# A change to a kernel

A Trainium2 kernel in Tile for eight cores. Each change is traced through the code before it is run; then its result is given, and at the end why.

## The inputs

From the reference program:

~~~python
D_MODEL = 2048
BATCH = 1
SEQ = 256
DEPTH = 1
N_MIXERS = 3
N_HEADS = 16
HEAD_DIM = D_MODEL // N_HEADS
D_FF = 4 * D_MODEL
CONV_WIDTH = 31
MOBA_BLOCK = 256
MOBA_TOPK = 3
MOBA_Q_CHUNK = 16
FOX_Q_BLOCK = 128
NORM_EPS = 1e-6
NEG_INF = -1e30
LAYER_MIXERS = tuple(i % N_MIXERS for i in range(DEPTH))
N_CONV = LAYER_MIXERS.count(0)
N_MOBA = LAYER_MIXERS.count(1)
N_FOX = LAYER_MIXERS.count(2)
kernel_name = 'hybrid_conv_moba_fox_decoder'
_drawn_inputs = setup_float32
def setup_float32(seed: int = 0) -> dict:
    key = jax.random.key(0)
    ks = iter(jax.random.split(key, 32))
    d = D_MODEL
    sd = d ** -0.5
    return {
        'x': _normal(next(ks), (BATCH, SEQ, d), 1.0),
        'c': _normal(next(ks), (BATCH, d), 1.0),
        'norm1_g': 1.0 + _normal(next(ks), (DEPTH, d), 0.02),
        'norm2_g': 1.0 + _normal(next(ks), (DEPTH, d), 0.02),
        'mod_w': _normal(next(ks), (DEPTH, d, 6 * d), 0.5 * sd),
        'mod_b': _normal(next(ks), (DEPTH, 6 * d), 0.02),
        'mlp_w1': _normal(next(ks), (DEPTH, d, D_FF), sd),
        'mlp_w2': _normal(next(ks), (DEPTH, D_FF, d), D_FF ** -0.5),
        'conv_w_in': _normal(next(ks), (N_CONV, d, 2 * d), sd),
        'conv_b_in': _normal(next(ks), (N_CONV, 2 * d), 0.02),
        'conv_dw_w': _normal(next(ks), (N_CONV, CONV_WIDTH, d), CONV_WIDTH ** -0.5),
        'conv_dw_b': _normal(next(ks), (N_CONV, d), 0.02),
        'conv_ln_g': 1.0 + _normal(next(ks), (N_CONV, d), 0.02),
        'conv_ln_b': _normal(next(ks), (N_CONV, d), 0.02),
        'conv_w_out': _normal(next(ks), (N_CONV, d, d), sd),
        'conv_b_out': _normal(next(ks), (N_CONV, d), 0.02),
        'moba_w_qkv': _normal(next(ks), (N_MOBA, d, 3 * d), sd),
        'moba_q_g': 1.0 + _normal(next(ks), (N_MOBA, HEAD_DIM), 0.02),
        'moba_k_g': 1.0 + _normal(next(ks), (N_MOBA, HEAD_DIM), 0.02),
        'moba_w_o': _normal(next(ks), (N_MOBA, d, d), sd),
        'fox_w_in': _normal(next(ks), (N_FOX, d, 4 * d + N_HEADS), sd),
        'fox_b_f': 2.0 + _normal(next(ks), (N_FOX, N_HEADS), 0.5),
        'fox_q_g': 1.0 + _normal(next(ks), (N_FOX, HEAD_DIM), 0.02),
        'fox_k_g': 1.0 + _normal(next(ks), (N_FOX, HEAD_DIM), 0.02),
        'fox_w_o': _normal(next(ks), (N_FOX, d, d), sd),
    }
def setup_float32(seed=0):
    import zlib
    import numpy as np
    out = dict(_drawn_inputs(seed))
    spreads = {}
    factors = {'norm1_g': 4.607,
     'norm2_g': 3.335,
     'conv_b_in': 4.783,
     'conv_ln_g': 4.246,
     'conv_ln_b': 4.767,
     'conv_b_out': 2.942,
     'conv_dw_b': 7.004}
    for name, (base, spread) in spreads.items():
        noise = np.random.default_rng([zlib.crc32(name.encode()), seed]).standard_normal(out[name].shape)
        drawn = base * np.exp(spread * noise) if base else spread * noise
        out[name] = jnp.asarray(drawn.astype(out[name].dtype))
    for name, factor in factors.items():
        out[name] = (out[name] * factor).astype(out[name].dtype)
    return out
def setup_inputs():
    return {k: jnp.asarray(v).astype(jnp.bfloat16) for k, v in setup_float32(0).items()}
~~~

## The kernel

This version passes the check below.

~~~python
from concourse import mybir
import concourse.bass as bass
from concourse.masks import make_identity
BF = mybir.dt.bfloat16
F32 = mybir.dt.float32
AF = mybir.ActivationFunctionType
OP = mybir.AluOpType
AX = mybir.AxisListType
GROUPS = [list(range(8))]
ALL = ("core_a", "core_b", "hbm")
TAPS = 31
EPS = 1e-6
R_DW, R_BIN, R_MODB, R_N1, R_N2, R_DWB, R_LNG, R_LNB, R_BOUT, NROWS = 0, 31, 33, 39, 40, 41, 42, 43, 44, 45
def input_shard_spec():
    return {
        "x": (None, None, ALL),
        "norm1_g": (None, ALL),
        "norm2_g": (None, ALL),
        "conv_dw_w": (None, None, ALL),
        "conv_dw_b": (None, ALL),
        "conv_ln_g": (None, ALL),
        "conv_ln_b": (None, ALL),
        "conv_b_out": (None, ALL),
        "conv_w_out": (None, None, ALL),
        "mlp_w1": (None, None, ALL),
        "mlp_w2": (None, ALL, None),
    }
def sync_dep(tc, frm, to, reason):
    tc.add_manual_dep(
        frm.ins, to.ins.name,
        mybir.DependencyInfo(mybir.DependencyClass.Sync, mybir.DependencyReason.DATA),
        reason=reason,
    )
def kernel(tc, ins, outs):
    ET = mybir.EngineType
    with (
        tc.sbuf_pool(name="wts", bufs=1) as wp,
        tc.sbuf_pool(name="act", bufs=1) as ap,
        tc.sbuf_pool(name="tmp", bufs=2) as tp,
        tc.psum_pool(name="acc", bufs=6) as accp,
        tc.psum_pool(name="misc", bufs=2) as mp,
        tc.manual_schedule(engines={ET.PE, ET.Activation, ET.DVE, ET.Pool, ET.SP}),
    ):
        build(tc, ins, outs[0], wp, ap, tp, accp, mp)
def build(tc, ins, out, wp, ap, tp, accp, mp):
    nc = tc.nc
    V, A, T, P, S = nc.vector, nc.scalar, nc.tensor, nc.gpsimd, nc.sync
    if True:
        def acc(name, dt=F32, cols=512):
            return accp.tile([128, cols], dt, tag="acc", name=name)
        def misc(name, dt=F32, cols=512):
            return mp.tile([128, cols], dt, tag="misc", name=name)
        def small(name, n=2):
            return ap.tile([128, n], F32, name=name)
        x_own = ap.tile([128, 2, 256], BF, name="x_own")
        c_row = ap.tile([16, 128], BF, name="c_row")
        crow = ap.tile([33, 256], BF, name="crow")
        crow1 = ap.tile([7, 256], BF, name="crow1")
        crow2 = ap.tile([5, 256], BF, name="crow2")
        w_out = wp.tile([128, 16, 256], BF, name="w_out")
        wo = ins["conv_w_out"][0].rearrange("(k p) n -> p k n", p=128)
        P.dma_start(out=w_out[:, 0:2, :], in_=wo[:, 0:2, :])
        A.dma_start(out=x_own[:], in_=ins["x"][0].rearrange("(b p) d -> p b d", p=128))
        dummy = small("dummy", 1)
        V.memset(dummy[:], 0.0)
        A.activation(dummy[:], dummy[:], AF.Silu)
        A.dma_start(out=c_row[:], in_=ins["c"][0].rearrange("(k p) -> k p", p=128))
        pid = S.partition_id()
        ident = ap.tile([128, 128], BF, name="ident")
        make_identity(nc, ident[:])
        zero16 = ap.tile([128, 256], BF, name="zero16")
        V.memset(zero16[:], 0.0)
        cpad = ap.tile([128, 16, 32], BF, name="cpad")
        V.memset(cpad[:], 0.0)
        eps_c = small("eps_c", 1)
        V.memset(eps_c[:], EPS)
        ones_c = ap.tile([128, 1], BF, name="ones_c")
        V.memset(ones_c[:], 1.0 / 2048)
        ones16 = ap.tile([128, 256], BF, name="ones16")
        V.memset(ones16[:], 1.0)
        one16 = ap.tile([128, 1], BF, name="one16")
        V.memset(one16[:], 1.0)
        u_pad = ap.tile([128, 2, 288], BF, name="u_pad")
        V.memset(u_pad[:], 0.0)
        hs = ap.tile([128, 2, 258], BF, name="hs")
        V.memset(hs[:, :, 257:258], 0.0)
        shpad = ap.tile([128, 16, 32], BF, name="shpad")
        V.memset(shpad[:], 0.0)
        identf = ap.tile([128, 128], F32, name="identf")
        V.tensor_copy(identf[:], ident[:])
        id32 = ap.tile([128, 32], BF, name="id32")
        with nc.allow_low_precision("a 0/1 pattern"):
            V.tensor_reduce(id32[:], ident[:].rearrange("p (j c) -> p c j", j=4), AX.X, OP.add)
        sel = ap.tile([128, 4, 32], BF, name="sel")
        V.tensor_copy(sel[:], ident[:].rearrange("p (g c) -> p g c", g=4))
        modSC = wp.tile([128, 16, 256], BF, tag="ma", name="modSC")
        modSH = wp.tile([128, 16, 256], BF, tag="mb", name="modSH")
        w_in = wp.tile([128, 16, 2, 256], BF, tag="w16", name="w_in")
        modG1 = wp.tile([128, 16, 256], BF, name="modG1")
        w1 = wp.tile([128, 16, 1024], BF, name="w1")
        mw = ins["mod_w"][0].rearrange("(k p) n -> p k n", p=128)
        loads = []
        def load(dst, src, gate=None, limit=1536):
            d = S.dma_start(out=dst, in_=src)
            n = 2
            for e in dst.shape:
                n *= e
            tot = n
            for dd, m in reversed(loads):
                tot += m
                if tot > limit * 1024:
                    sync_dep(tc, d, dd, "throttle")
                    break
            if gate is not None:
                sync_dep(tc, d, gate, "exchange first")
            loads.append((d, n))
            return d
        def load_mod(dst, chunk, gate=None):
            for q in range(2):
                load(dst[:, 8 * q:8 * q + 8, :], mw[:, 8 * q:8 * q + 8, bass.ds(pid * 256 + 2048 * chunk, 256)],
                     gate if q == 0 else None)
        wi = ins["conv_w_in"][0].rearrange("(k p) (h n) -> p k h n", p=128, h=2)
        def load_win(k0, k1, gate=None):
            for h in range(2):
                load(w_in[:, k0:k1, h, :], wi[:, k0:k1, h, bass.ds(pid * 256, 256)], gate)
                gate = None
        w1r = ins["mlp_w1"][0].rearrange("(k p) n -> p k n", p=128)
        w1v = w1r.rearrange("p (r i) n -> p i r n", i=2)
        w1t = w1.rearrange("p (r i) n -> p i r n", i=2)
        w2r = ins["mlp_w2"][0].rearrange("(k p) n -> p k n", p=128)
        load_mod(modSC, 1)
        S.dma_start(out=crow1[0:6, :],
                    in_=ins["mod_b"][0].rearrange("(j d) -> j d", j=6)[:, bass.ds(pid * 256, 256)])
        S.dma_start(out=crow1[6:7, :], in_=ins["norm1_g"][:, :])
        load_win(0, 2)
        S.dma_start(out=crow[R_DW:R_DW + 31, :], in_=ins["conv_dw_w"][0])
        S.dma_start(out=crow[R_BIN:R_BIN + 2, :],
                    in_=ins["conv_b_in"][0].rearrange("(j d) -> j d", j=2)[:, bass.ds(pid * 256, 256)])
        ex = ap.tile([128, 4096], BF, name="ex")
        xT_all = ex.rearrange("p (r j t) -> p r j t", r=8, j=2)
        v_all = ex.rearrange("p (j r t) -> p j r t", r=8, j=2)
        o_all = ex.rearrange("p (q r t) -> p q r t", r=8, q=2)
        sx_all = ap.tile([128, 8, 2], F32, name="sx_all")
        m_all = ap.tile([128, 8, 2], F32, name="m_all")
        sh_all = ap.tile([128, 8, 2], F32, name="sh_all")
        ln_all = ap.tile([128, 8, 4], F32, name="ln_all")
        h_all = ap.tile([128, 2, 8, 258], BF, name="h_all")
        s2_all = ap.tile([128, 8, 2], F32, name="s2_all")
        recv = ap.tile([128, 8, 256], BF, name="recv")
        recv1 = ap.tile([128, 2048], BF, name="recv1")
        with tc.collective(
            replica_groups=GROUPS, sems=25,
            shared_outs=[ex[:], sx_all[:], m_all[:], sh_all[:], ln_all[:], h_all[:], s2_all[:], recv[:], recv1[:]],
        ) as cc:
            sems = list(cc.sems)
            def gather(dst, src, pattern="R p f -> S p R f"):
                sem = sems.pop(0)
                n = cc.remote_dma_broadcast_einops(dst, src, remote_sem=sem, repeat=pattern)
                cc.wait_inc(sem, n, acquire=[dst])
            def warm(n, pool=misc):
                ps = pool("warm")
                for _ in range(n):
                    T.matmul(ps[:, 0:256], lhsT=zero16[:, 0:128], rhs=zero16[:], start=True, stop=True)
            def mv_part(ps, w, n, lhs, ks):
                for k in ks:
                    g = k % 4
                    op = T.matmul(ps[32 * g:32 * g + 32, 0:n], lhsT=lhs[:, k, :], rhs=w[:, k, 0:n],
                                  start=(k < 4), stop=(k >= 12), tile_position=(0, 32 * g))
                return op
            rows_op = [None]
            def mv_rows(ps, n, name):
                rows = tp.tile([128, 256], BF, tag="mrows3", name="mr_" + name, bufs=3)
                rows_op[0] = A.copy(rows[:, 0:n], ps[:, 0:n])
                return rows
            def mv_cols(rows, n, name, pool=misc):
                cp = pool("mc_" + name)
                for b in range(n // 128):
                    T.matmul(cp[:, b:b + 1], lhsT=rows[:, 128 * b:128 * b + 128], rhs=one16[:], start=True, stop=True)
                return cp
            def row_bcast(ps, col0, col):
                T.transpose(ps[:, col0:col0 + 128], col.to_broadcast([128, 128]), identf[:])
            def rstd_cols(dst, mean_sq, name):
                t = small("rt_" + name)
                A.activation(t[:], mean_sq, AF.Sqrt, bias=eps_c[:])
                V.reciprocal(dst, t[:])
            warm(8)
            sx = small("sx")
            junk = ap.tile([128, 256], F32, name="junk")
            for b in range(2):
                A.activation(junk[:], x_own[:, b, :], AF.Square, scale=2048 ** -0.5, accum_out=sx[:, b:b + 1])
            gather(sx_all[:], sx[:])
            xT = ap.tile([128, 2, 256], BF, name="xT")
            xps = misc("xps", BF, 1024)
            for j in range(2):
                for b in range(2):
                    T.transpose(xps[:, 256 * j + 128 * b:256 * j + 128 * b + 128],
                                x_own[:, b, 128 * j:128 * j + 128], ident[:])
            cps = misc("cps", BF, 1024)
            T.transpose(cps[:, 0:16], c_row[:], ident[0:16, 0:16])
            A.activation(cpad[:, :, 0], cps[:, 0:16], AF.Silu)
            A.activation(dummy[:], dummy[:], AF.Sqrt)
            V.tensor_copy(xT[:], xps[:, 0:512].rearrange("p (j t) -> p j t", j=2))
            gather(xT_all[:].rearrange("p r j t -> p r (j t)"), xT[:].rearrange("p j t -> p (j t)"))
            ccol = ap.tile([128, 2, NROWS], F32, name="ccol")
            def con(row, j=None):
                return ccol[:, :, row] if j is None else ccol[:, j, row:row + 1]
            def const_cols(rows, n, r0, name, pool=misc):
                kps = pool("kps_" + name, BF, 1024)
                for j in range(2):
                    T.transpose(kps[:, 64 * j:64 * j + n], rows[:, 128 * j:128 * j + 128], ident[0:n, 0:n])
                V.tensor_copy(ccol[:, :, r0:r0 + n], kps[:, 0:128].rearrange("p (j n) -> p j n", j=2)[:, :, 0:n])
            warm(6)
            ps = misc("mv_sc1")
            mv_part(ps, modSC, 256, cpad, range(8))
            warm(4)
            const_cols(crow1, 7, R_MODB, "1")
            mv_part(ps, modSC, 256, cpad, range(8, 16))
            m1 = small("m1")
            V.tensor_scalar(m1[:], con(R_MODB + 1), 1.0, None, OP.add)
            sc1r = mv_rows(ps, 256, "sc1")
            sxt = small("sxt")
            V.tensor_reduce(sxt[:], sx_all[:].rearrange("p r b -> p b r"), AX.X, OP.add)
            r1 = small("r1")
            rstd_cols(r1[:], sxt[:], "x")
            A.activation(dummy[:], dummy[:], AF.Sigmoid)
            mA = mv_cols(sc1r, 256, "sc1")
            rps = misc("rps")
            for b in range(2):
                row_bcast(rps, 128 * b, r1[:, b:b + 1])
            mcol = small("mcol")
            ma_op = V.tensor_tensor(mcol[:], mA[:, 0:2], m1[:], OP.add)
            V.tensor_tensor(mcol[:], mcol[:], con(R_N1), OP.mult)
            gather(m_all[:], mcol[:])
            rstd1 = ap.tile([128, 256], F32, name="rstd1")
            V.tensor_copy(rstd1[:], rps[:, 0:256])
            load_win(2, 5, ma_op)
            load_win(5, 8)
            shw = mw[:, :, bass.ds(pid * 256, 256)]
            load(modSH[:, 0:8, :], shw[:, 0:8])
            load_win(8, 11)
            load(modSH[:, 8:16, :], shw[:, 8:16])
            load_win(11, 13)
            load_win(13, 16)
            g2bps = acc("g2bps")
            T.matmul(g2bps[:, 0:256], lhsT=ident[0:7, 5:6].to_broadcast([7, 128]), rhs=crow1[:, :],
                     start=True, stop=True)
            warm(8)
            xg = ap.tile([128, 8, 2, 256], BF, name="xg")
            for r in range(8):
                for j in range(2):
                    V.scalar_tensor_tensor(xg[:, r, j, :], xT_all[:, r, j, :], m_all[:, r, j:j + 1], rstd1[:],
                                           OP.mult, OP.mult)
            g2bias = ap.tile([128, 256], F32, name="g2bias")
            V.tensor_scalar(g2bias[:], g2bps[:, 0:256], 1.0, None, OP.add)
            u_ps = {}
            for j in range(2):
                for h in range(2):
                    u_ps[h, j] = acc(f"u{h}{j}")
            def s1(j, h, k):
                return T.matmul(u_ps[h, j][:, 0:256], lhsT=w_in[:, k, h, 128 * j:128 * j + 128],
                         rhs=xg[:, k // 2, k % 2, :], start=(k == 0), stop=(k == 15))
            def s1_k(ks):
                for k in ks:
                    for j in range(2):
                        for h in range(2):
                            op = s1(j, h, k)
                return op
            s1_k(range(5))
            const_cols(crow, 33, R_DW, "0")
            diag = ap.tile([128, 2, 32, 32], BF, name="diag")
            P.memset(diag[:, :, TAPS, :], 0.0)
            for j in range(2):
                P.tensor_tensor(diag[:, j, 0:TAPS], id32[:].unsqueeze(1).to_broadcast([128, TAPS, 32]),
                                ccol[:, j, R_DW:R_DW + TAPS].unsqueeze(2).to_broadcast([128, TAPS, 32]), OP.mult)
            s1_k(range(5, 8))
            ps = misc("mv_sh1")
            mv_part(ps, modSH, 256, cpad, range(8))
            s1_op = s1_k(range(8, 10))
            s1_k(range(10, 11))
            mv_part(ps, modSH, 256, cpad, range(8, 16))
            s1_k(range(11, 12))
            sh1r = mv_rows(ps, 256, "sh1")
            sh_rows = rows_op[0]
            mS = mv_cols(sh1r, 256, "sh1")
            shcol = small("shcol")
            sh_op = V.tensor_tensor(shcol[:], mS[:, 0:2], con(R_MODB + 0), OP.add)
            gather(sh_all[:], shcol[:])
            V.tensor_copy(shpad[:, :, 0], sh_all[:].rearrange("p r j -> p (r j)"))
            s1_k(range(12, 14))
            win_f = w_in[:].rearrange("p k h n -> p k (h n)")
            bps = misc("bps")
            for j in range(2):
                s1(j, 1, 14)
            mv_part(bps, win_f, 512, shpad, range(16))
            brow = tp.tile([128, 512], BF, tag="mrows", name="mr_b")
            bcol = ap.tile([128, 2, 2], F32, name="bcol")
            for h in (1, 0):
                A.copy(brow[:, 256 * h:256 * h + 256], bps[:, 256 * h:256 * h + 256])
            for j in range(2):
                s1(j, 0, 14)
            for h in (1, 0):
                for j in range(2):
                    s1(j, h, 15)
                mB = mv_cols(brow[:, 256 * h:256 * h + 256], 256, f"bias{h}")
                V.tensor_tensor(bcol[:, h, :], mB[:, 0:2], con(R_BIN + h), OP.add)
            load(w_out[:, 2:7, :], wo[:, 2:7, :], s1_op)
            load(w_out[:, 7:11, :], wo[:, 7:11, :], sh_rows)
            load(w_out[:, 11:16, :], wo[:, 11:16, :])
            g1w = mw[:, :, bass.ds(pid * 256 + 2048 * 2, 256)]
            load(modG1[:, 0:8, :], g1w[:, 0:8])
            for r, n in ((R_N2, "norm2_g"), (R_DWB, "conv_dw_b"),
                         (R_LNG, "conv_ln_g"), (R_LNB, "conv_ln_b"), (R_BOUT, "conv_b_out")):
                S.dma_start(out=crow2[r - 40:r - 39, :], in_=ins[n][:, :])
            load(modG1[:, 8:16, :], g1w[:, 8:16])
            modB = [wp.tile([128, 16, 256], BF, tag=("ma", "mb")[q], name=f"modB{q}") for q in range(2)]
            load_mod(modB[0], 4)
            sh2w = mw[:, :, bass.ds(pid * 256 + 2048 * 3, 256)]
            load(modB[1][:, 0:5, :], sh2w[:, 0:5])
            def load_w1(i, r, half=None, gate=None, limit=1536):
                c = slice(0, 1024) if half is None else slice(512 * half, 512 * half + 512)
                return load(w1t[:, i, r, c], w1v[:, i, r, c], gate, limit)
            sg = [ap.tile([128, 256], F32, name=f"sg{j}") for j in range(2)]
            for j in range(2):
                A.activation(sg[j][:], u_ps[1, j][:, 0:256], AF.Sigmoid, bias=bcol[:, 1, j:j + 1])
            A.activation(dummy[:], dummy[:], AF.Sqrt)
            pts = []
            for j in range(2):
                V.scalar_tensor_tensor(u_pad[:, j, 30:286], u_ps[0, j][:, 0:256], bcol[:, 0, j:j + 1], sg[j][:],
                                       OP.add, OP.mult)
                cps = [(misc if j == 1 and i > 1 else acc)(f"cp{j}{i}") for i in range(4)]
                for s in range(8):
                    for i in range(4):
                        T.matmul(cps[i][:, 0:259], lhsT=diag[32 * i:32 * i + 32, j, 4 * s:4 * s + 4, :],
                                 rhs=u_pad[32 * i:32 * i + 32, j, 4 * s:4 * s + 259],
                                 start=(s == 0), stop=(s == 7), tile_position=(32 * i, 0))
                pt = ap.tile([128, 4, 260], BF, name=f"pt{j}")
                pts.append((pt, cps))
            vf = ap.tile([128, 2, 256], F32, name="vf")
            v16 = ap.tile([128, 2, 256], BF, name="v16")
            q16 = ap.tile([128, 2, 256], BF, name="q16")
            st_ps = acc("st_ps")
            def evac_conv(j):
                pt, cps = pts[j]
                for i in range(4):
                    (A.copy if i % 2 == 0 else V.tensor_copy)(pt[:, i, 0:259], cps[i][:, 0:259])
            def combine(j):
                pt = pts[j][0]
                cv = [acc(f"cv{j}{b}") for b in range(2)]
                for b in range(2):
                    for g in range(4):
                        for i in range(4):
                            T.matmul(cv[b][32 * i:32 * i + 32, 0:128], lhsT=sel[:, g, :],
                                     rhs=pt[:, i, g + 128 * b:g + 128 * b + 128],
                                     start=(g == 0), stop=(g == 3), tile_position=(0, 32 * i))
                return cv
            def squares(j, cv):
                if j == 0:
                    for b in range(2):
                        V.tensor_scalar(v16[:, j, 128 * b:128 * b + 128], cv[b][:, 0:128], con(R_DWB, j), None, OP.add)
                        c = 1 - b
                        q_op = A.activation(q16[:, j, 128 * c:128 * c + 128], cv[c][:, 0:128], AF.Square,
                                            bias=con(R_DWB, j))
                    return q_op
                b = slice(0, 128)
                V.tensor_scalar(v16[:, j, b], cv[0][:, 0:128], con(R_DWB, j), None, OP.add)
                V.scalar_tensor_tensor(q16[:, j, b], cv[0][:, 0:128], con(R_DWB, j), v16[:, j, b], OP.add, OP.mult)
                b = slice(128, 256)
                A.activation(q16[:, j, b], cv[1][:, 0:128], AF.Square, bias=con(R_DWB, j))
                q_op = A.activation(v16[:, j, b], cv[1][:, 0:128], AF.Identity, bias=con(R_DWB, j))
                return q_op
            def stats(j):
                for s, b in ((0, 0), (1, 1), (0, 1), (1, 0)) if j == 0 else ((0, 0), (1, 1), (1, 0), (0, 1)):
                    src, cidx = (v16, q16)[s], 2 * s + b
                    T.matmul(st_ps[:, cidx:cidx + 1], lhsT=src[:, j, 128 * b:128 * b + 128], rhs=ones_c[:],
                             start=(j == 0 and cidx == 0), stop=(j == 1), skip_group_check=True)
            evac_conv(0)
            const_cols(crow2, 5, R_N2, "2", acc)
            evac_conv(1)
            cv0 = combine(0)
            squares(0, cv0)
            cv1 = combine(1)
            stats(0)
            q_op = squares(1, cv1)
            stats(1)
            st = small("st", 4)
            V.tensor_copy(st[:], st_ps[:, 0:4])
            gather(ln_all[:], st[:])
            for j, cv in enumerate((cv0, cv1)):
                for b in range(2):
                    A.activation(vf[:, j, 128 * b:128 * b + 128], cv[b][:, 0:128], AF.Identity, bias=con(R_DWB, j))
            for k0, k1 in ((5, 9), (9, 12), (12, 16)):
                load(modB[1][:, k0:k1, :], sh2w[:, k0:k1], q_op if k0 == 5 else None)
            load_w1(0, 0)
            load_w1(0, 1, 0)
            def mod_mm(w, n):
                ps = acc("mv_" + n)
                mv_part(ps, w, 256, cpad, range(16))
                return ps
            g1ps = mod_mm(modG1, "g1")
            g1r = mv_rows(g1ps, 256, "g1")
            sc2ps = mod_mm(modB[0], "sc2")
            sc2r = mv_rows(sc2ps, 256, "sc2")
            lt = small("lt", 4)
            V.tensor_reduce(lt[:], ln_all[:].rearrange("p r b -> p b r"), AX.X, OP.add)
            lps = misc("lps")
            for b in range(2):
                row_bcast(lps, 128 * b, lt[:, b:b + 1])
            var = small("var")
            for b in range(2):
                V.scalar_tensor_tensor(var[:, b:b + 1], lt[:, b:b + 1], lt[:, b:b + 1], lt[:, 2 + b:3 + b],
                                       OP.mult, OP.subtract)
            V.tensor_scalar(var[:], var[:], -1.0, 0.0, OP.mult, OP.max)
            sd = small("sd")
            A.activation(sd[:], var[:], AF.Sqrt, bias=eps_c[:])
            rl = small("rl")
            V.reciprocal(rl[:], sd[:])
            warm(4, acc)
            lps2 = misc("lps2")
            for b in range(2):
                row_bcast(lps2, 128 * b, rl[:, b:b + 1])
            z = [ap.tile([128, 256], F32, name=f"z{j}") for j in range(2)]
            for j in range(2):
                V.tensor_tensor(z[j][:], vf[:, j, :], lps[:, 0:256], OP.subtract)
            vT = ap.tile([128, 2, 256], BF, name="vT")
            halves = [slice(128 * b, 128 * b + 128) for b in range(2)]
            v_ops = []
            for b in range(2):
                t = halves[b]
                for j in range(2):
                    V.scalar_tensor_tensor(z[j][:, t], z[j][:, t], con(R_LNG, j), lps2[:, t], OP.mult, OP.mult)
                    v_ops.append(A.activation(vT[:, j, t], z[j][:, t], AF.Silu, bias=con(R_LNB, j)))
                    gather(v_all[:, j, :, t], vT[:, j, t])
            load_w1(0, 1, 1, v_ops[3], 1024)
            load_w1(0, 2, 0, None, 1024)
            mcs = [mv_cols(r, 256, n, acc) for r, n in ((g1r, "g1"), (sc2r, "sc2"))]
            warm(8, acc)
            sh2ps = mod_mm(modB[1], "sh2")
            sh2r = mv_rows(sh2ps, 256, "sh2")
            warm(4, acc)
            g1p = small("g1p")
            V.scalar_tensor_tensor(g1p[:], mcs[0][:, 0:2], 1.0, con(R_MODB + 2), OP.add, OP.add)
            gb = small("gb")
            V.tensor_tensor(gb[:], g1p[:], con(R_BOUT), OP.mult)
            sc2 = small("sc2")
            V.tensor_tensor(sc2[:], mcs[1][:, 0:2], con(R_MODB + 4), OP.add)
            gs2 = small("gs2")
            V.scalar_tensor_tensor(gs2[:], sc2[:], 1.0, con(R_N2), OP.add, OP.mult)
            gg = small("gg")
            V.tensor_tensor(gg[:], g1p[:], gs2[:], OP.mult)
            xb = ap.tile([128, 2, 256], F32, name="xb")
            xbg = ap.tile([128, 2, 256], F32, name="xbg")
            for i in range(2):
                A.activation(xb[:, i, :], xT[:, i, :], AF.Identity, bias=gb[:, i:i + 1])
                V.tensor_scalar(xbg[:, i, :], xT[:, i, :], gb[:, i:i + 1], gs2[:, i:i + 1], OP.add, OP.mult)
            x1T = ap.tile([128, 2, 256], F32, name="x1T")
            sq = ap.tile([128, 2, 256], BF, name="sq")
            gates = []
            for b in range(2):
                t = halves[b]
                y_ps = [acc(f"y{b}{i}") if b == 0 else misc(f"y{b}{i}") for i in range(2)]
                for i, j in ((0, 0), (1, 0), (0, 1), (1, 1)):
                    if True:
                        for r in range(8):
                            y_op = T.matmul(y_ps[i][:, 0:128], lhsT=w_out[:, 2 * r + j, 128 * i:128 * i + 128],
                                            rhs=v_all[:, j, r, t], start=(j == 0 and r == 0), stop=(j == 1 and r == 7))
                        gates.append(y_op)
                if b == 0:
                    mS2 = mv_cols(sh2r, 256, "sh2", acc)
                for i in range(2):
                    V.scalar_tensor_tensor(hs[:, i, t], y_ps[i][:, 0:128], gg[:, i:i + 1], xbg[:, i, t],
                                           OP.mult, OP.add)
                    c = slice(0, 128) if b == 0 else slice(128, 258)
                    gather(h_all[:, i, :, c], hs[:, i, c])
                for i in range(2):
                    V.scalar_tensor_tensor(x1T[:, i, t], y_ps[i][:, 0:128], g1p[:, i:i + 1], xb[:, i, t],
                                           OP.mult, OP.add)
                    A.activation(sq[:, i, t], x1T[:, i, t], AF.Square)
                if b == 0:
                    V.tensor_tensor(hs[:, :, 256], mS2[:, 0:2], con(R_MODB + 3), OP.add)
            load_w1(0, 2, 1, gates[3], 1024)
            load_w1(0, 3, 0, None, 1024)
            load_w1(0, 3, 1, gates[6], 1024)
            load_w1(0, 4, 0, None, 1024)
            load_w1(0, 4, 1, None, 1024)
            for r in range(5, 8):
                load_w1(0, r, None, None, 1024)
            for r in range(8):
                load_w1(1, r, None, None, 1024)
            w2t = [wp.tile([128, 4, 2048], BF, tag=("w16", "w2b")[q], name=f"w2_{q}") for q in range(2)]
            modG2 = wp.tile([128, 16, 256], BF, tag="ma", name="modG2")
            for f in range(7):
                load(w2t[f // 4][:, f % 4, :], w2r[:, f, :])
            for c in range(0, 2048, 1024):
                load(w2t[1][:, 3, c:c + 1024], w2r[:, 7, c:c + 1024])
            load_mod(modG2, 5)
            u2 = ap.tile([128, 8, 256], BF, name="u2")
            def w1_mm(ps, f, i, r, start, stop, c0=0, c1=257):
                T.matmul(ps[:, c0:c1], lhsT=w1[:, 2 * r + i, 128 * f:128 * f + 128], rhs=h_all[:, i, r, c0:c1],
                         start=start, stop=stop, skip_group_check=True)
            rstd2 = ap.tile([128, 256], F32, name="rstd2")
            def w1_post(ps, f):
                b = tp.tile([128, 1], F32, tag="b1", name="b1")
                z = tp.tile([128, 256], F32, tag="z1", name="z1")
                V.tensor_copy(b[:], ps[:, 256:257])
                V.tensor_tensor(z[:], ps[:, 0:256], rstd2[:], OP.mult)
                V.tensor_scalar(z[:], z[:], b[:], 0.0, OP.add, OP.max)
                A.activation(u2[:, f, :], z[:], AF.Square)
            NF = 7
            early = [(r, f) for r in range(2) for f in range(6)] + [(2, f) for f in range(4)]
            f_ps = [acc(f"f{f}") for f in range(6)]
            x1t = ap.tile([128, 2, 256], F32, name="x1t")
            def x1_rows(b):
                xp = misc("xp")
                for i in range(2):
                    T.transpose(xp[:, 128 * i:128 * i + 128], x1T[:, i, 128 * b:128 * b + 128], identf[:])
                V.tensor_copy(x1t[:, b, :], xp[:, 0:256])
            for c0, c1 in ((0, 128), (128, 257)):
                for r, f in early:
                    w1_mm(f_ps[f], f, 0, r, r == 0 and c0 == 0, False, c0, c1)
                if c0 == 0:
                    x1_rows(0)
                    x1_rows(1)
            s2_ps = misc("s2_ps")
            for i in range(2):
                for b in range(2):
                    T.matmul(s2_ps[:, 2 * i + b:2 * i + b + 1], lhsT=sq[:, i, 128 * b:128 * b + 128], rhs=ones_c[:],
                             start=True, stop=True)
            s2 = small("s2")
            V.tensor_copy(s2[:], s2_ps[:, 0:2])
            V.tensor_tensor(s2[:], s2[:], s2_ps[:, 2:4], OP.add)
            gather(s2_all[:], s2[:])
            f_ps.append(misc("f6"))
            for f in (4, 5):
                w1_mm(f_ps[f], f, 0, 2, False, False)
            for r in range(3):
                w1_mm(f_ps[6], 6, 0, r, r == 0, False)
            def w1_tiles(i, rs):
                for r in rs:
                    for f in range(NF):
                        w1_mm(f_ps[f], f, i, r, False, False)
            w1_tiles(0, range(3, 8))
            w1_tiles(1, range(6))
            s2t = small("s2t")
            V.tensor_reduce(s2t[:], s2_all[:].rearrange("p r b -> p b r"), AX.X, OP.add)
            r2 = small("r2")
            rstd_cols(r2[:], s2t[:], "2")
            r2ps = misc("r2ps")
            for b in range(2):
                row_bcast(r2ps, 128 * b, r2[:, b:b + 1])
            V.tensor_copy(rstd2[:], r2ps[:, 0:256])
            for f in range(NF):
                for r in (6, 7):
                    w1_mm(f_ps[f], f, 1, r, False, r == 7)
                w1_post(f_ps[f], f)
            for f in range(NF, 8):
                ps = acc(f"f{f}")
                for i in range(2):
                    for r in range(8):
                        w1_mm(ps, f, i, r, i == 0 and r == 0, i == 1 and r == 7)
                w1_post(ps, f)
            part0 = ap.tile([128, 8, 256], BF, name="part0")
            part1 = ap.tile([128, 8, 4, 64], BF, name="part1")
            x1c = ap.tile([128, 4, 64], F32, name="x1c")
            for q in range(4):
                for g in range(4):
                    S.dma_start(out=x1c[32 * g:32 * g + 32, q, :],
                                in_=x1t[32 * q:32 * q + 32, 1, 64 * g:64 * g + 64])
            w2v = [w[:].rearrange("p k (s c) -> p k s c", s=8) for w in w2t]
            def b0_mm(ps, g, f):
                T.matmul(ps[:], lhsT=u2[:, f, 0:128], rhs=w2v[f // 4][:, f % 4, 2 * g:2 * g + 2, :],
                         start=(f == 0), stop=(f == 7))
            def q_mm(ps, q, fs, s0=0, ns=8):
                for f in fs:
                    for g in range(4):
                        T.matmul(ps[32 * g:32 * g + 32, 0:64 * ns], lhsT=u2[:, f, 128 + 32 * q:160 + 32 * q],
                                 rhs=w2v[f // 4][:, f % 4, s0:s0 + ns, 64 * g:64 * g + 64],
                                 start=(f == 0), stop=(f == 7), tile_position=(0, 32 * g))
            def q_evac(eng, ps, q, s0=0, ns=8):
                return eng(part1[:, s0:s0 + ns, q, :], ps[:, 0:64 * ns].rearrange("p (s c) -> p s c", c=64))
            def exchange(dst, src):
                sem = sems.pop(0)
                inc = cc.remote_dma_broadcast_einops(dst, src, remote_sem=sem, rearrange="R p S f -> S p R f")
                cc.wait_inc(sem, inc, acquire=[dst])
            def recv_q(q0, nq):
                return recv1[:, 512 * q0:512 * (q0 + nq)].rearrange("p (r f) -> p r f", r=8)
            def send_q(q0, nq):
                exchange(recv_q(q0, nq), part1[:, :, q0:q0 + nq, :].rearrange("p s q c -> p s (q c)"))
            def finish_q(q0, nq, sp=None):
                n = 64 * nq
                if sp is None:
                    sp = acc("sum")
                    for r in range(8):
                        T.matmul(sp[:, 0:n], lhsT=ident[:], rhs=recv_q(q0, nq)[:, r, :], start=(r == 0), stop=(r == 7))
                ft = tp.tile([128, 128], F32, tag="ft1", name="ft1")
                for q in range(nq):
                    c = slice(64 * q, 64 * q + 64)
                    f_op = V.tensor_tensor(ft[:, c], sp[:, c], g2c[:], OP.mult)
                for q in range(nq):
                    c = slice(64 * q, 64 * q + 64)
                    fo = tp.tile([128, 64], BF, tag="fo1", name="fo1", bufs=4)
                    op = V.tensor_tensor(fo[:], ft[:, c], x1c[:, q0 + q, :], OP.add)
                    gather(o_all[32 * (q0 + q):32 * (q0 + q) + 32, 1].rearrange("t r (g c) -> t r g c", g=4),
                           fo[:].rearrange_multi_partition("(g t) c -> g t c", g=4), "R g t c -> S t R g c")
                return f_op
            def store(t0, t1, r0=0, r1=8):
                r = slice(r0, r1)
                return S.dma_start(out=out[0, t0:t1, :].rearrange("p (r c) -> p r c", r=8)[:, r],
                                   in_=o_all[t0 % 128:(t1 - 1) % 128 + 1, t0 // 128, r])
            ps0 = [acc(f"o0{g}") for g in range(4)]
            for f in range(8):
                for g in range(4):
                    b0_mm(ps0[g], g, f)
            for g in range(4):
                (V.tensor_copy if g % 2 == 0 else A.copy)(
                    part0[:, 2 * g:2 * g + 2, :].rearrange("p s c -> p (s c)"), ps0[g][:])
            exchange(recv[:], part0[:])
            sums = [ap.tile([128, 256], F32, name=f"sum{e}") for e in range(3)]
            def sum_add(eng, e, a, b):
                eng.tensor_tensor(sums[e][:], a, b, OP.add)
            sum_add(P, 0, recv[:, 0, :], recv[:, 1, :])
            sum_add(P, 0, sums[0][:], recv[:, 2, :])
            sum_add(V, 1, recv[:, 3, :], recv[:, 4, :])
            sum_add(V, 2, recv[:, 5, :], recv[:, 6, :])
            sum_add(V, 1, sums[1][:], recv[:, 7, :])
            sum_add(V, 2, sums[1][:], sums[2][:])
            ps = [acc(f"o1q{q}") for q in range(2)]
            q_mm(ps[0], 0, range(8))
            gps = misc("mv_g2")
            mv_part(gps, modG2, 256, cpad, range(16))
            g2r = mv_rows(gps, 256, "g2")
            q_mm(ps[1], 1, range(3))
            g2ps = misc("g2ps")
            for g in range(4):
                T.matmul(g2ps[32 * g:32 * g + 32, 0:256], lhsT=ones16[:, 0:32], rhs=g2r[:], start=True, stop=True,
                         tile_position=(0, 32 * g))
            g2b = ap.tile([128, 256], F32, name="g2b")
            V.tensor_tensor(g2b[:], g2ps[:, 0:256], g2bias[:], OP.add)
            sum_add(V, 1, sums[0][:], sums[2][:])
            q_mm(ps[1], 1, range(3, 8))
            for q in range(2):
                q_evac(A.copy, ps[q], q)
            send_q(0, 2)
            ft = ap.tile([128, 256], F32, name="ft0")
            V.tensor_tensor(ft[:], sums[1][:], g2b[:], OP.mult)
            fo = ap.tile([128, 256], BF, name="fo0")
            V.tensor_tensor(fo[:], ft[:], x1t[:, 0, :], OP.add)
            gather(o_all[:, 0], fo[:])
            g2c = ap.tile([128, 64], F32, name="g2c")
            for g in range(4):
                A.copy(g2c[32 * g:32 * g + 32, :], g2b[32 * g:32 * g + 32, 64 * g:64 * g + 64])
            ps2 = acc("o1q2")
            q_mm(ps2, 2, range(8))
            q_evac(A.copy, ps2, 2)
            sa = ap.tile([128, 128], F32, name="sa")
            for q in range(2):
                c = slice(64 * q, 64 * q + 64)
                V.tensor_reduce(sa[:, c], recv_q(0, 2)[:, :, c].rearrange("p r c -> p c r"), AX.X, OP.add)
            send_q(2, 1)
            finish_q(0, 2, sa)
            ps3 = [acc(f"o1q3{h}") for h in range(2)]
            e_ops = []
            for h in range(2):
                q_mm(ps3[h], 3, range(8), 4 * h, 4)
                e_ops.append(q_evac((A.copy, V.tensor_copy)[h], ps3[h], 3, 4 * h, 4))
            send_q(3, 1)
            for h in range(2):
                sync_dep(tc, store(64 * h, 64 * h + 64), e_ops[1], "exchanges first")
            finish_q(2, 1)
            warm(3, acc)
            c_op = finish_q(3, 1)
            for t0, t1 in ((128, 192), (192, 224)):
                sync_dep(tc, store(t0, t1), c_op, "exchanges first")
            store(224, 256)
~~~

## The check

Each version is built for the chip and then run in the instruction-level simulator with its race detector on. The run must end, and the outputs must be finite and agree with the reference within bounds. A version can fail by a data race, a semaphore race, a deadlock, NaN or inf, wrong values, a read of memory that it has not written, or a refusal by the build. The simulator fills memory that was never written with NaN and refuses most reads of bytes that still belong to an earlier tile. Tile gives a tile its slot at its first write; tiles of one tag take their slots in the order in which the code first writes them, while other ready work may be reordered; a deadlock over slots is found when the kernel is built.

## Change 1, to the kernel above

~~~diff
--- before.py
+++ after.py
@@ -180,9 +180,7 @@
             def row_bcast(ps, col0, col):
                 T.transpose(ps[:, col0:col0 + 128], col.to_broadcast([128, 128]), identf[:])
             def rstd_cols(dst, mean_sq, name):
-                t = small("rt_" + name)
-                A.activation(t[:], mean_sq, AF.Sqrt, bias=eps_c[:])
-                V.reciprocal(dst, t[:])
+                A.activation(dst, mean_sq, AF.Abs_reciprocal_sqrt, bias=eps_c[:])
             warm(8)
             sx = small("sx")
             junk = ap.tile([128, 256], F32, name="junk")
@@ -198,17 +196,17 @@
             cps = misc("cps", BF, 1024)
             T.transpose(cps[:, 0:16], c_row[:], ident[0:16, 0:16])
             A.activation(cpad[:, :, 0], cps[:, 0:16], AF.Silu)
-            A.activation(dummy[:], dummy[:], AF.Sqrt)
+            A.activation(dummy[:], dummy[:], AF.Abs_reciprocal_sqrt)
             V.tensor_copy(xT[:], xps[:, 0:512].rearrange("p (j t) -> p j t", j=2))
             gather(xT_all[:].rearrange("p r j t -> p r (j t)"), xT[:].rearrange("p j t -> p (j t)"))
             ccol = ap.tile([128, 2, NROWS], F32, name="ccol")
             def con(row, j=None):
                 return ccol[:, :, row] if j is None else ccol[:, j, row:row + 1]
-            def const_cols(rows, n, r0, name, pool=misc):
+            def const_cols(rows, n, r0, name, pool=misc, eng=V):
                 kps = pool("kps_" + name, BF, 1024)
                 for j in range(2):
                     T.transpose(kps[:, 64 * j:64 * j + n], rows[:, 128 * j:128 * j + 128], ident[0:n, 0:n])
-                V.tensor_copy(ccol[:, :, r0:r0 + n], kps[:, 0:128].rearrange("p (j n) -> p j n", j=2)[:, :, 0:n])
+                eng.tensor_copy(ccol[:, :, r0:r0 + n], kps[:, 0:128].rearrange("p (j n) -> p j n", j=2)[:, :, 0:n])
             warm(6)
             ps = misc("mv_sc1")
             mv_part(ps, modSC, 256, cpad, range(8))
@@ -322,7 +320,7 @@
             sg = [ap.tile([128, 256], F32, name=f"sg{j}") for j in range(2)]
             for j in range(2):
                 A.activation(sg[j][:], u_ps[1, j][:, 0:256], AF.Sigmoid, bias=bcol[:, 1, j:j + 1])
-            A.activation(dummy[:], dummy[:], AF.Sqrt)
+            A.activation(dummy[:], dummy[:], AF.Abs_reciprocal_sqrt)
             pts = []
             for j in range(2):
                 V.scalar_tensor_tensor(u_pad[:, j, 30:286], u_ps[0, j][:, 0:256], bcol[:, 0, j:j + 1], sg[j][:],
@@ -374,7 +372,7 @@
                     T.matmul(st_ps[:, cidx:cidx + 1], lhsT=src[:, j, 128 * b:128 * b + 128], rhs=ones_c[:],
                              start=(j == 0 and cidx == 0), stop=(j == 1), skip_group_check=True)
             evac_conv(0)
-            const_cols(crow2, 5, R_N2, "2", acc)
+            const_cols(crow2, 5, R_N2, "2", acc, P)
             evac_conv(1)
             cv0 = combine(0)
             squares(0, cv0)
@@ -409,11 +407,8 @@
             for b in range(2):
                 V.scalar_tensor_tensor(var[:, b:b + 1], lt[:, b:b + 1], lt[:, b:b + 1], lt[:, 2 + b:3 + b],
                                        OP.mult, OP.subtract)
-            V.tensor_scalar(var[:], var[:], -1.0, 0.0, OP.mult, OP.max)
-            sd = small("sd")
-            A.activation(sd[:], var[:], AF.Sqrt, bias=eps_c[:])
             rl = small("rl")
-            V.reciprocal(rl[:], sd[:])
+            A.activation(rl[:], var[:], AF.Abs_reciprocal_sqrt, bias=eps_c[:], scale=-1.0)
             warm(4, acc)
             lps2 = misc("lps2")
             for b in range(2):
~~~

### Trace

1. The diff, hunk by hunk.
- `rstd_cols`: the tile `rt_x`/`rt_2` goes; one `A.activation(dst, mean_sq, AF.Abs_reciprocal_sqrt, bias=eps_c[:])` writes `r1` or `r2` [128,2] F32 in SBUF.
- After the `cpad` Silu: the `dummy` table warm-up changes its function from Sqrt to Abs_reciprocal_sqrt.
- `const_cols`: new parameter `eng=V`; the copy from `kps` (a PSUM tile, tag misc or acc) to `ccol` runs on `eng`.
- After the Sigmoid pair: the second `dummy` warm-up changes function likewise.
- `const_cols(crow2, 5, R_N2, "2", acc, P)`: pool acc, engine `P`, rows 40..44 of `ccol`.
- Variance: the `V.tensor_scalar` with -1.0 and max 0.0 goes, as do `sd` and the reciprocal; `rl` comes from `A.activation(rl[:], var[:], AF.Abs_reciprocal_sqrt, bias=eps_c[:], scale=-1.0)`.

2. `rstd_cols`, values. For "x", `sxt` is the sum over 8 cores of sums of squares scaled by (2048^-0.5)^2 = 1/2048, so it is the mean square, close to 1. The old result is 1/sqrt(ms + 1e-6). The new one is 1/sqrt(|ms + 1e-6|), the same where the argument is positive, and a sum of squares is not negative. The scale is applied before the bias, as `func(scale * in + bias)`, so eps is inside the root. For "2", `s2t` sums `sq` times `ones_c` = 1/2048, again a positive mean. Values agree apart from the table's accuracy, which the Trainium skill does not give for this function.

3. `rstd_cols`, ordering. `sxt` is written by `V.tensor_reduce`, and read by A; `dst` = `r1` is written by A and read by `row_bcast` on T. The wait V to A on `sxt` existed before, and the wait V to T on `r1` becomes A to T. These are whole-tile dependencies on `sxt` and `r1` that Tile tracks; no hand-written `sync_dep` names an instruction in the removed block. `eps_c` was written at the start by V. Does a later user lose order through the missing reciprocal? `r1` has only `row_bcast` as reader, and `r2` likewise. It closes.

4. The dummy hunks. `dummy` is set to 0.0, then Silu(0) = 0. The first Abs_reciprocal_sqrt takes 0 with no bias and may give infinity. Does that reach an output? `dummy` is next read by `A.activation(dummy[:], dummy[:], AF.Sigmoid)`: Sigmoid of +inf is 1 if the function is evaluated by its limit, and the second Abs_reciprocal_sqrt of 1 is 1. No other line reads `dummy`, so the value leaves by no gather or store. Whether an infinity in a scratch tile counts as a failure is not stated beyond the outputs having to be finite. A possible trouble, not a certain one. In the old code Sqrt(0) = 0 and Sigmoid(0) = 0.5.

5. `const_cols` with `eng=V`. Calls for `crow1` ("1") and `crow` ("0") pass no engine, so `V.tensor_copy` stays for rows 33..39 and 0..32. The default argument `V` is bound in `build` before the `def`. Nothing changes there.

6. `const_cols(crow2, 5, R_N2, "2", acc, P)`. The parameters are `rows=crow2, n=5, r0=40, name="2", pool=acc, eng=P`. `kps = pool("kps_" + name, BF, 1024)` gives `acc("kps_2", BF, 1024)`, that is `accp.tile([128, 1024], BF, tag="acc")` from `tc.psum_pool(name="acc", bufs=6)`: 1024 x 2 B = 2048 B, one PSUM bank. T transposes 5 rows into columns 0..4 and 64..68. Then `eng.tensor_copy(ccol[:, :, 40:45], kps[:, 0:128]...[:, :, 0:5])` becomes `P.tensor_copy` with `P = nc.gpsimd`. Its source is in PSUM, its destination in SBUF.
Can this engine read PSUM? The Trainium skill's page "PSUM — Partial Sum Buffer" gives GpSimdE neither read nor write access, and says a GpSimd instruction with a PSUM operand fails the compiler back end's verifier.
Could the call be routed elsewhere? `P` is the explicit engine, not the engine-agnostic form, and `manual_schedule` lists `ET.Pool` among the engines, so nothing printed moves it. The other calls on `P` in the kernel are consistent with the limit: `P.memset(diag...)` and `P.tensor_tensor(diag..., id32, ccol)` have SBUF operands, `sum_add(P, 0, recv..)` reads `recv` and `sums` in SBUF, and `P.dma_start` loads `w_out`. This copy is the first Pool operand in PSUM. The instruction is emitted on every path, since the call is unconditional.

7. The variance hunk, sign. `scalar_tensor_tensor(var, lt, lt, lt[2+b], mult, subtract)` gives mean*mean - meansq = -variance. The old step multiplied by -1 and clamped at 0; then sqrt(var + eps) and reciprocal. The new activation computes func(-1.0 * var + 1e-6) = 1/sqrt(|variance + 1e-6|). The sign is right. The clamp only acts where rounding makes variance negative; could that be met? `lt` holds means of `v16` and `q16` over 2048 channels, with conv outputs that vary across channels and `conv_dw_b` scaled by 7.004 giving spread about 0.14, so the variance is far above rounding of bf16 squares. The absolute value would guard the root anyway. It closes.

8. The variance hunk, ordering. `var` by V, `rl` by A, then `row_bcast(lps2, ..., rl)` on T. `small("sd")` vanishes, a 2-column tile from a bufs=1 pool; space shrinks. The two-column scalars have sole readers. It closes.

9. Slots around hunk 5. `kps_2` holds one of the 6 acc slots until its reader finishes; only the reader's engine changed, so allocation order over tag "acc" is as before.

10. Weighing. The hunks on the root are equivalent in value and ordered through `r1`, `r2` and `rl`; the `dummy` infinity stays in scratch at worst. The copy on Pool out of `kps_2` is illegal whatever the schedule, and is met at build, before any simulated value exists. The forecast is that the build refuses the kernel at `eng.tensor_copy` in the `crow2` call.

Verdict before the run: the build refuses it (chance of passing: 3 in 100).

### Result

The version was refused by the build.

~~~text
ValueError: I-544 (InstTensorCopy): ins[0], tensor 'kps_2_541', is in PSUM, which the Pool engine (nc.gpsimd) cannot read or write, and the compiler refuses it. Issue this instruction on nc.vector or nc.scalar, or give it a tensor in SBUF
~~~

## Trying a fix

Step 6 of the trace found this fault. The message's ins[0], tensor 'kps_2_541', is the acc tile that const_cols(crow2, 5, R_N2, "2", acc, P) fills by transposes, and I-544 (InstTensorCopy) is its eng.tensor_copy on nc.gpsimd. The repair passes V there, one of the two engines named.

~~~diff
--- before.py
+++ after.py
@@ -373,5 +373,5 @@
                              start=(j == 0 and cidx == 0), stop=(j == 1), skip_group_check=True)
             evac_conv(0)
-            const_cols(crow2, 5, R_N2, "2", acc, P)
+            const_cols(crow2, 5, R_N2, "2", acc, V)
             evac_conv(1)
             cv0 = combine(0)
~~~

The copy returns to the engine that made it in the passing kernel, and no other Pool compute instruction has a PSUM operand. The slot order of tag acc is unchanged. The new risk is what the refusal hid: Abs_reciprocal_sqrt may be unsupported, and on the zeroed dummy it may give infinity, which a check on intermediate values could report. The root hunks agree in value and sign, so a pass is more likely than not. Chance of passing: 77 in 100.

The patched version stopped with an error in the simulator.

~~~text
concourse.bass_interp.WorkerFailure: Worker process crashed during simulation: 1 (exit code 1), 2 (exit code 1), 3 (exit code 1), 4 (exit code 1), 5 (exit code 1), 6 (exit code 1), 7 (exit code 1), 8 (exit code 1)
Worker 1 raised AssertionError: Valid range for Abs_reciprocal_sqrt on the Scalar Engine is ±[6.462348535570529e-27, 1.5845631558379571e29], got 0.0
(The other workers' errors are in this exception's `raised`, and on stderr.)
~~~

### A second try, on top of the first

The first fault is gone: the kernel now builds and reaches the simulator, and the fault it hid shows. Worker 1 says that Abs_reciprocal_sqrt accepts magnitudes from 6.462348535570529e-27 to 1.5845631558379571e29 and got 0.0. V.memset(dummy[:], 0.0) gives zero, the first Silu keeps it at zero, and the changed A.activation(dummy[:], dummy[:], AF.Abs_reciprocal_sqrt) has no bias. Sqrt accepted that zero in the passing kernel. The calls in rstd_cols and for rl add eps_c, 1e-6, to positive quantities. The second dummy call follows Sigmoid, so it is not at zero. The repair here gives the first call an argument in range. Seeding dummy with 1.0 does so and keeps the whole chain near one, whereas a bias of eps_c there would send about 1000 into Sigmoid.

~~~diff
--- before.py
+++ after.py
@@ -63,5 +63,5 @@
         A.dma_start(out=x_own[:], in_=ins["x"][0].rearrange("(b p) d -> p b d", p=128))
         dummy = small("dummy", 1)
-        V.memset(dummy[:], 0.0)
+        V.memset(dummy[:], 1.0)
         A.activation(dummy[:], dummy[:], AF.Silu)
         A.dma_start(out=c_row[:], in_=ins["c"][0].rearrange("(k p) -> k p", p=128))
~~~

From 1.0 the chain gives Silu 0.731, inverse root 1.170, Sigmoid 0.763, inverse root 1.145, all in range. No line outside the chain reads dummy, so no output depends on it, and no instruction, tile or wait is added. What remains is whether the real calls stay in range and agree: the mean squares and the variance are positive with eps added, and the sign of scale=-1.0 is right. A pass is likely. Chance of passing: 90 in 100.

The patched version passed the check.

The run confirms that V for the `crow2` copy and a `dummy` seed of 1.0 together pass; the seed was not run without the first edit, and the patched version was not run on a chip. The patch removes both faults and adds no wait. The seed only brings the scratch argument into the simulator's range: no output depends on `dummy`, and no run here shows that the zero would do harm on a chip. It gives up the part of the change that put this copy on Pool. The `eng` parameter remains, now with `V` at each call.

## Why change 1 failed

The deciding rule for the first fault is that GpSimd can neither read nor write PSUM; the message and the Trainium skill's page "PSUM — Partial Sum Buffer" both give it. It does not depend on order or timing, and the call is unconditional, so each build meets it. Before the change the copy was on `V`, and VectorE may read PSUM.

The second fault showed once the build passed. The simulator requires the argument of Abs_reciprocal_sqrt to lie in a stated range, which excludes zero, even where the result is thrown away. Before the change the first warm-up of `dummy` was a Sqrt, which the simulator accepted at zero.

On a chip. The build refuses this version, so no program exists and nothing reaches a chip.

The trace in hindsight. The forecast was right for the version as changed. Step 6 decided it: it bound `eng=P`, found `kps` in a PSUM pool and cited the rule on GpSimd. Its numbers recount correctly: 1024 x 2 B = 2048 B, one bank; rows 40 to 44; transposes at columns 0 and 64.

Step 4 pointed at the right line, the first Abs_reciprocal_sqrt of 0, but looked for the trouble in an infinite result. The run after the first fix stopped on the argument itself. So step 10's "the `dummy` infinity stays in scratch at worst" was false: the worst was a second failure. Step 4's values after the infinity, Sigmoid giving 1 and the second inverse root 1, were never reached.

The patched version keeps the merged root in `rstd_cols` and in `rl`, so its pass supports steps 2, 3, 7 and 8 for this check. Step 7's remark that the absolute value would guard the root holds only against a negative argument: an argument of zero is outside the accepted range, and the removed clamp had kept it at 1e-6 or more.

To carry over. When a change hands a helper a different engine, list every operand of the instruction that the engine now issues and the pool each comes from: an instruction that reads or writes a PSUM tile cannot go to Pool. When it changes an activation function, test the argument at each call against the new function's range, warm-up calls on scratch included.
